# A change to a kernel

A Trainium2 kernel in Tile for eight cores. Each change is traced through the code before it is run; then its result is given, and at the end why.

## The inputs

From the reference program:

~~~python
D_MODEL = 1024
BATCH = 1
SEQ = 512
DEPTH = 2
N_MIXERS = 2
N_CONV = (DEPTH + 1) // 2
N_ATTN = DEPTH // 2
CONV_WIDTH = 31
N_HEADS = 16
HEAD_DIM = D_MODEL // N_HEADS
BLOCK_Q = 128
PEER_HEADS = 8
PEER_DQ = 256
PEER_DQH = PEER_DQ // 2
N_KEYS = 128
N_EXPERTS = N_KEYS * N_KEYS
PEER_TOPK = 16
PEER_CHUNK = 128
ADA_CHUNKS = 6
EPS = 1e-6
kernel_name = 'hybrid_conv_stickbreak_peer_adaln'
_drawn_inputs = setup_float32
def setup_float32(seed: int = 0) -> dict:
    key = jax.random.key(0)
    ks = jax.random.split(key, 24)
    D = D_MODEL
    n = jax.random.normal
    f = jnp.float32
    inv = D ** -0.5
    return {
        'x': n(ks[0], (BATCH, SEQ, D), f),
        'c': n(ks[1], (BATCH, D), f),
        'ada_w': n(ks[2], (DEPTH, D, ADA_CHUNKS * D), f) * (0.5 * inv),
        'ada_b': n(ks[3], (DEPTH, ADA_CHUNKS * D), f) * 0.01,
        'norm_mix_g': 1.0 + 0.02 * n(ks[4], (DEPTH, D), f),
        'norm_ffn_g': 1.0 + 0.02 * n(ks[5], (DEPTH, D), f),
        'cv_w_in': n(ks[6], (N_CONV, D, 2 * D), f) * inv,
        'cv_b_in': n(ks[7], (N_CONV, 2 * D), f) * 0.01,
        'cv_w_dw': n(ks[8], (N_CONV, CONV_WIDTH, D), f) * CONV_WIDTH ** -0.5,
        'cv_b_dw': n(ks[9], (N_CONV, D), f) * 0.01,
        'cv_ln_g': 1.0 + 0.02 * n(ks[10], (N_CONV, D), f),
        'cv_ln_b': n(ks[11], (N_CONV, D), f) * 0.01,
        'cv_w_out': n(ks[12], (N_CONV, D, D), f) * inv,
        'cv_b_out': n(ks[13], (N_CONV, D), f) * 0.01,
        'sb_w_qkv': n(ks[14], (N_ATTN, D, 3 * N_HEADS * HEAD_DIM), f) * inv,
        'sb_w_o': n(ks[15], (N_ATTN, N_HEADS * HEAD_DIM, D), f) * (N_HEADS * HEAD_DIM) ** -0.5,
        'pk_w_q': n(ks[16], (DEPTH, D, PEER_HEADS * PEER_DQ), f) * inv,
        'pk_keys': n(ks[17], (DEPTH, PEER_HEADS, 2, N_KEYS, PEER_DQH), f) * PEER_DQH ** -0.5,
        'pk_u': n(ks[18], (DEPTH, N_EXPERTS, D), f) * inv,
        'pk_v': n(ks[19], (DEPTH, N_EXPERTS, D), f),
        'final_g': 1.0 + 0.02 * n(ks[20], (D,), f),
    }
def setup_float32(seed=0):
    import zlib
    import numpy as np
    out = dict(_drawn_inputs(seed))
    spreads = {}
    factors = {'norm_mix_g': 2.736,
     'cv_b_in': 4.221,
     'cv_b_dw': 3.205,
     'cv_ln_g': 2.922,
     'cv_ln_b': 4.126,
     'cv_b_out': 3.014,
     'final_g': 2.939}
    for name, (base, spread) in spreads.items():
        noise = np.random.default_rng([zlib.crc32(name.encode()), seed]).standard_normal(out[name].shape)
        drawn = base * np.exp(spread * noise) if base else spread * noise
        out[name] = __import__('jax').numpy.asarray(drawn.astype(out[name].dtype))
    for name, factor in factors.items():
        out[name] = (out[name] * factor).astype(out[name].dtype)
    return out
def setup_inputs():
    return {k: jnp.asarray(v).astype(jnp.bfloat16) for k, v in setup_float32(0).items()}
~~~

## The kernel

This version passes the check below. Parts that the changes do not touch are left out, as marked.

~~~python
from concourse import mybir
import concourse.bass as bass
BF = mybir.dt.bfloat16
F16 = mybir.dt.float16
F32 = mybir.dt.float32
I32 = mybir.dt.int32
ALU = mybir.AluOpType
ACTF = mybir.ActivationFunctionType
AX = mybir.AxisListType
ET = mybir.EngineType
S8 = ("core_a", "core_b", "hbm")
GROUPS = [list(range(8))]
EPS = 1e-6
NEG = -3.0e38
SYNC = mybir.DependencyInfo(mybir.DependencyClass.Sync, mybir.DependencyReason.DATA)
def input_shard_spec():
    return {
        "c": (None, S8),
        "ada_w": (None, S8, None),
        "cv_w_dw": (None, None, S8),
        "cv_b_dw": (None, S8),
        "pk_w_q": (None, None, S8),
        "pk_keys": (None, S8, None, None, None),
# ... lines 24 to 26 left out
def kernel(tc, ins, outs):
    nc = tc.nc
    out = outs[0]
    V, A, P, T, SP = nc.vector, nc.scalar, nc.gpsimd, nc.tensor, nc.sync
    pid = SP.partition_id()
    with (
        tc.sbuf_pool(name="c", bufs=1) as cp,
        tc.sbuf_pool(name="big", bufs=1) as big,
        tc.psum_pool(name="psum", bufs=8) as pp,
    ):
        def psum(dt=F32, n=None):
            return pp.tile([128, n or (512 if dt == F32 else 1024)], dt, name="ps", tag="ps")
        def exchange(dst, src, **kw):
            with tc.collective(replica_groups=GROUPS, shared_outs=[dst], sems=1) as cc:
                inc = cc.remote_dma_broadcast_einops(dst, src, remote_sem=cc.sems[0], **kw)
                cc.wait_inc(cc.sems[0], inc, acquire=[dst], expected_ns=2500)
        def reduce_exchange(dst, src, pattern):
            with tc.collective(replica_groups=GROUPS, shared_ins=[src], shared_outs=[dst], sems=1) as cc:
                inc = cc.remote_dma_broadcast_einops(dst, src, remote_sem=cc.sems[0], reduce=pattern, op=ALU.add)
                cc.wait_inc(cc.sems[0], inc, acquire=[dst], acquire_for_writing=[src], expected_ns=2500)
        def bc(ap, shape, axis):
            return ap.unsqueeze(axis).to_broadcast(shape)
        flight = []
        def load(out_, in_, depth=2):
            i = SP.dma_start(out=out_, in_=in_)
            if len(flight) >= depth:
                tc.add_manual_dep(i.ins, flight[-depth].ins.name, SYNC, reason="bound the loads in flight")
            flight.append(i)
            return i
        vg = cp.tile([32, 128], BF, name="vg")
        vr = cp.tile([34, 128], BF, name="vr")
        vw = cp.tile([32, 128], BF, name="vw")
        cT = cp.tile([128, 1], BF, name="cT")
# ... lines 60 to 70 stand in the diff
            A.dma_start(out=vg[16:32, :], in_=ins["norm_ffn_g"].rearrange("l (r q) -> (l r) q", q=128))
        ada = [big.tile([128, 6144], BF, name=f"ada{l}", offset=81920 + 12288 * l) for l in range(2)]
        def load_ada(l, *parts):
            for i in parts:
# ... lines 75 to 92 stand in the diff
        def load_wo(m, src):
            wo[m] = big.tile([128, 8, 1024], BF, name=f"wo{m}", offset=65536)
            for k in range(8):
                load(wo[m][:, k, :], src[128 * k:128 * k + 128, :], depth=2 if m else 3)
# ... lines 97 to 105 stand in the diff
                load(nat[l, a][:], ins["pk_u"][l, 128 * a:128 * a + 128, :], depth=2 if l else 3)
        def load_v(l):
            for a in range(16):
# ... lines 109 to 115 stand in the diff
        load_routing(0)
        load_u(0, *range(5, 16))
        load_ada(1, *range(6))
        onesf = cp.tile([128, 128], F32, name="onesf")
        P.memset(onesf[:], 1.0)
        id16 = cp.tile([128, 128], F16, name="id16")
        P.affine_select(out=id16[:], in_=onesf[:], pattern=[[-1, 128]], compare_op=ALU.is_equal, fill=0.0, base=0, channel_multiplier=1)
        idb = cp.tile([128, 128], BF, name="idb")
        V.tensor_copy(idb[:], id16[:])
        mean16 = cp.tile([128, 128], F16, name="mean16")
# ... lines 126 to 131 stand in the diff
        va = cp.tile([128, 128], F32, name="va")
        vc = cp.tile([128, 34], F32, name="vc")
        vwc = cp.tile([128, 32], F32, name="vwc")
        gmix = [va[:, 8 * l:8 * l + 8] for l in range(2)]
        gffn = [va[:, 16 + 8 * l:24 + 8 * l] for l in range(2)]
        lng, lnb, bout, fing = vc[:, 0:8], vc[:, 8:16], vc[:, 16:24], vc[:, 24:32]
        bin0, bin1, wdw, bdw = vc[:, 32:33], vc[:, 33:34], vwc[:, 0:31], vwc[:, 31:32]
        SH = [128, 8, 32]
        def flat(ap):
            return ap.rearrange("p a b -> p (a b)")
        def rsqrt(y, v, n):
            t = cp.tile([128, n], F32, name=f"nt{n}", tag=f"nt{n}", bufs=2)
            w = cp.tile([128, n], F32, name=f"nw{n}", tag=f"nw{n}", bufs=2)
            V.tensor_scalar(out=y.bitcast(I32), in0=v.bitcast(I32), scalar1=-0.5, scalar2=1597463007.0, op0=ALU.mult, op1=ALU.add)
            V.tensor_tensor(out=t[:], in0=y, in1=y, op=ALU.mult)
            V.tensor_scalar(out=y, in0=y, scalar1=0.37480021, scalar2=None, op0=ALU.mult)
            V.tensor_tensor(out=t[:], in0=t[:], in1=v, op=ALU.mult)
            V.scalar_tensor_tensor(out=w[:], in0=t[:], scalar=-3.337006270686025, in1=t[:], op0=ALU.add, op1=ALU.mult)
            V.scalar_tensor_tensor(out=y, in0=w[:], scalar=5.005098142192727, in1=y, op0=ALU.add, op1=ALU.mult)
        M = [None, None]
        msums = {}
        def mod_sums(l, j0, j1, i0=None, i1=None):
            i0, i1 = (j0, j1) if i0 is None else (i0, i1)
            pm = psum()
            if (l, j0) not in msums:
                msums[l, j0] = cp.tile([128, 8 * (j1 - j0)], F32, name=f"ms{l}{j0}")
            for b in range(8 * i0, 8 * i1):
                T.matmul(pm[:, b:b + 1], ada[l][:, 128 * b:128 * b + 128], ca[:], start=b == 8 * i0, stop=True, skip_group_check=True)
            (V.tensor_copy if j0 else A.copy)(msums[l, j0][:, 8 * (i0 - j0):8 * (i1 - j0)], pm[:, 8 * i0:8 * i1])
# ... lines 161 to 164 left out
        def mod_use(l, j0, j1):
            mg = msums[l, j0]
            if j0 == 0:
                M[l] = cp.tile([128, 6, 8], F32, name=f"m{l}")
            m = M[l][:, j0:j1, :]
            V.tensor_reduce(out=flat(m), in_=mg[:].rearrange("p r j -> p j r"), axis=AX.X, op=ALU.add)
            V.tensor_tensor(out=flat(m), in0=flat(m), in1=va[:, 32 + 48 * l + 8 * j0:32 + 48 * l + 8 * j1], op=ALU.add)
            for (j, g) in ((1, gmix[l]), (4, gffn[l])):
                if j0 <= j < j1:
                    V.scalar_tensor_tensor(out=M[l][:, j, :], in0=M[l][:, j, :], scalar=1.0, in1=g, op0=ALU.add, op1=ALU.mult)
        def mod(l, name):
            return M[l][:, ("b1", "a1", "g1", "b2", "a2", "g2").index(name), :]
        kT = {}
        def transpose_keys(l):
            kT[l] = cp.tile([128, 2, 128], BF, name="kT")
            ps = psum(BF)
            for c in range(2):
                T.transpose(ps[:, 128 * c:128 * c + 128], kn[l][:, c, :], idb[:])
            V.tensor_copy(flat(kT[l][:]), ps[:, 0:256])
        def transpose_u(l, *tiles):
            for a in tiles:
                UT[l, a] = big.tile([128, 1024], BF, name=f"UT{l}{a}", offset=(RB if l else RA) + 2048 * a)
                ps = psum(BF)
                for c in range(8):
# ... lines 189 to 202 stand in the diff
        xa = [cp.tile(SH, F32, name=f"xa{h}") for h in range(2)]
        hall = [None, None]
        def residual(h, pz, g, j0, j1, square=None):
            n = j1 - j0
            d = cp.tile([128, 8, 32], F32, name=f"dres{h}")
            V.tensor_tensor(out=d[:, j0:j1, :], in0=pz[:, 0:32 * n].rearrange("p (a b) -> p a b", b=32), in1=bc(g[:, j0:j1], [128, n, 32], 2), op=ALU.mult)
            V.tensor_tensor(out=xres[h][:, j0:j1, :], in0=xres[h][:, j0:j1, :], in1=d[:, j0:j1, :], op=ALU.add)
            if square is A:
                A.activation(flat(sqx[h][:, j0:j1, :]), flat(xres[h][:, j0:j1, :]), ACTF.Square)
            else:
                V.tensor_tensor(out=sqx[h][:, j0:j1, :], in0=xres[h][:, j0:j1, :], in1=xres[h][:, j0:j1, :], op=ALU.mult)
        def project_residual(h, src, w, g1, square=None):
            pj = psum()
            for j in range(8):
# ... lines 217 to 227 stand in the diff
            t = cp.tile([128, 8, 256], F16, name=f"hall{h}")
            exchange(t[:], flat(hm[:]), repeat="R p f -> S p R f")
            v = t[:].rearrange("p r (c t) -> p r c t", t=32)
# ... lines 231 to 281 stand in the diff
            if k0 == 0:
                dw[h] = psum()
            pc = dw[h]
            for k in range(k0, k1):
                T.matmul(pc[:, 0:256], diag[:, k, :], u[:, 256 * h + 2 + k:256 * h + 258 + k], start=k == 0, stop=k == 30)
            if k1 < 31:
                return
            cvs = cp.tile([128, 256], F16, name=f"cvs{h}")
            A.activation(cvs[:], pc[:, 0:256], ACTF.Identity, bias=bdw)
            cvr[h] = cp.tile(SH, F16, name=f"cvr{h}")
            exchange(cvr[h][:], cvs[:].rearrange("p (s t) -> p s t", t=32), rearrange="R p S f -> S p R f")
        xsT = {}
        def conv_residual_in(h):
            ps = psum(BF)
            xsT[h] = ps
            for k in range(8):
                T.transpose(ps[:, 32 * k:32 * k + 32], xs[h][:, 128 * k:128 * k + 128], idb[0:32, 0:32])
        def conv_residual_add(h):
            ps = xsT[h]
            V.tensor_tensor(out=xres[h][:], in0=ps[:, 0:256].rearrange("p (a b) -> p a b", b=32), in1=bc(gb[:], SH, 2), op=ALU.add)
        xc, yh = {}, {}
        def conv_ln_mean(h):
            pmu = psum()
            for k in range(8):
                T.matmul(pmu[:, 0:32], mean16[:], cvr[h][:, k, :], start=k == 0, stop=k == 7)
            xc[h] = xa[h]
            V.tensor_tensor(out=xc[h][:], in0=cvr[h][:], in1=bc(pmu[:, 0:32], SH, 1), op=ALU.subtract)
# ... lines 309 to 315 stand in the diff
            ysg = cp.tile(SH, F32, name=f"dres{h}")
            A.activation(flat(ysg[:]), flat(xc[h][:]), ACTF.Sigmoid)
            yh[h] = cp.tile(SH, F16, name=f"hm{h}")
            V.tensor_tensor(out=yh[h][:], in0=xc[h][:], in1=ysg[:], op=ALU.mult)
        iota7 = cp.tile([128, 128], I32, name="iota7")
        code = cp.tile([128, 2, 69], I32, name="code")
        iotan = cp.tile([128, 128, 16], F16, name="iotan")
        nones = cp.tile([128, 128], F16, name="nones")
        ntri = cp.tile([128, 128], F16, name="ntri")
        cmask = cp.tile([128, 128], F16, name="cmask")
        nmask = cp.tile([128, 128], F16, name="nmask")
        def late_constants():
            P.iota(iota7[:], pattern=[[1, 128]], base=0, channel_multiplier=0)
            P.iota(code[:, :, 0:32], pattern=[[0, 2], [16, 2], [1, 16]], base=0, channel_multiplier=0)
            P.iota(code[:, :, 32:47], pattern=[[0, 2], [16, 3], [1, 5]], base=32, channel_multiplier=0)
            P.iota(code[:, :, 47:69], pattern=[[0, 2], [16, 11], [1, 2]], base=80, channel_multiplier=0)
            for g in range(4):
                P.iota(iotan[:, 32 * g:32 * g + 32, :], pattern=[[1, 32], [0, 16]], base=32 * g, channel_multiplier=0, allow_small_or_imprecise_dtypes=True)
            P.memset(nones[:], -1.0)
            P.affine_select(out=ntri[:], in_=nones[:], pattern=[[-1, 128]], compare_op=ALU.is_ge, fill=0.0, base=0, channel_multiplier=1)
            P.affine_select(out=cmask[:], in_=onesf[:], pattern=[[1, 128]], compare_op=ALU.is_gt, fill=0.0, base=0, channel_multiplier=-1)
            P.tensor_scalar(out=nmask[:], in0=cmask[:], scalar1=1.0, scalar2=60000.0, op0=ALU.subtract, op1=ALU.mult)
        sk, tops, best, rt, RT, onehot, act, gr, yr = {}, {}, {}, {}, {}, {}, {}, {}, {}
        def scores(l, h, fill):
            pq = psum()
            for c in range(2):
                for k in range(8):
                    T.matmul(pq[:, 256 * c:256 * c + 256], wq[l][:, k, 128 * c:128 * c + 128], hall[h](k), start=k == 0, stop=k == 7)
            qT = cp.tile([128, 2, 256], F16, name=f"qT{h}")
            A.copy(flat(qT[:]), pq[:])
            fill()
            sk[h] = cp.tile([128, 4, 128], F32, name=f"sk{h}")
            pss = psum()
            for i in range(2):
                for c in range(2):
                    T.matmul(pss[:, 256 * i + 128 * c:256 * i + 128 * c + 128], qT[:, c, 128 * i:128 * i + 128], kT[l][:, c, :], start=True, stop=True)
# ... lines 352 to 354 left out
        def choose(l, h):
# ... lines 356 to 364 left out
            for (i0, ni, nj, s0) in ((0, 2, 16, 0), (2, 3, 5, 32), (5, 11, 2, 47)):
                shp = [128, 2, ni, nj]
                V.tensor_tensor(
                    out=cand[:, :, s0:s0 + ni * nj].rearrange("p h (i j) -> p h i j", j=nj),
                    in0=bc(tops[:, :, 0, i0:i0 + ni], shp, 3), in1=bc(tops[:, :, 1, 0:nj], shp, 2), op=ALU.add)
# ... lines 370 to 383 left out
            V.tensor_tensor(out=df[:], in0=best[:], in1=best[:, :, 0:1].to_broadcast([128, 2, 16]), op=ALU.subtract)
            ex = cp.tile([128, 2, 16], F32, name=f"ex{h}")
            A.activation(flat(ex[:]), flat(df[:]), ACTF.Exp)
            rk = cp.tile([128, 2, 32], I32, name=f"rk{h}")
            bi = flat(best[:]).bitcast(I32)
# ... lines 389 to 396 left out
            for c in range(2):
                V.tensor_tensor(out=ohr[c][:], in0=ohr[c][:], in1=bc(tif[:, :, c, :], shp, 3), op=ALU.mult)
            zs = cp.tile([128, 2], F32, name=f"zs{h}")
            V.tensor_reduce(out=zs[:], in_=ex[:], axis=AX.X, op=ALU.add)
            for c in range(2):
                with nc.allow_low_precision(reason="sum of one nonzero integer below 128"):
                    V.tensor_reduce(out=rt[h][:, 1 + c, :].rearrange("p (h k) -> p h k", k=16), in_=ohr[c][:].rearrange("p h r k -> p h k r"), axis=AX.X, op=ALU.add)
            rz = cp.tile([128, 2], F32, name=f"rz{h}")
            V.reciprocal(rz[:], zs[:])
            V.tensor_tensor(out=rt[h][:, 0, :].rearrange("p (a b) -> p a b", b=16), in0=ex[:], in1=bc(rz[:], [128, 2, 16], 2), op=ALU.mult)
        def send_choices(l, h):
            pr = psum(F16)
            for v in range(3):
                for i in range(2):
                    T.transpose(pr[0:16, 0:768].rearrange("p (s v t) -> p s v t", v=3, t=32)[:, 4 * i:4 * i + 4, v, :], rt[h][:, v, 16 * i:16 * i + 16], id16[:])
            rs16 = cp.tile([16, 8, 96], F16, name="rs16")
            V.tensor_copy(flat(rs16[:]), pr[0:16, 0:768])
            RT[h] = cp.tile([128, 96], F16, name=f"RT{h}")
            exchange(RT[h][:], rs16[:], rearrange="R k S f -> S (R k) f")
        def onehots(l, h):
            gate, i1v, i2v = RT[h][:, 0:32], RT[h][:, 32:64], RT[h][:, 64:96]
            i1i = cp.tile([128, 2, 32], I32, name="i1i")
            ob = [cp.tile([128, 128, 16], F16, name="ob", tag="ob", bufs=2) for _ in range(2)]
# ... lines 420 to 431 left out
            V.tensor_tensor(out=olo[:], in0=olo[:], in1=bc(gate, [128, 8, 32], 1), op=ALU.mult)
            for p in range(2):
                if p:
                    V.tensor_tensor(out=ob[p][:], in0=iotan[:], in1=bc(i2v[:, 16:32], shp, 1), op=ALU.is_equal)
                oa = cp.tile(shp, F16, name="oa", tag="oa", bufs=2)
# ... lines 437 to 441 left out
        def gates(l, h, p):
            ob, oa = onehot[h, p]
# ... lines 444 to 462 left out
        def weigh(l, h):
            for a in range(0, 16, 2):
                for b in range(2):
                    av = act[h][:, a + b, :].rearrange("p (s q t) -> p s q t", q=2, t=16)
                    V.tensor_tensor(out=av, in0=av, in1=gr[h][:, :, :, a + b, :].rearrange("p q s t -> p s q t"), op=ALU.mult)
        def expert_out(l, h, j, n, last):
            yp = yr[h, "out"] if (h, "out") in yr else None
            if yp is None:
                yp = cp.tile([128, 8, 4, 32], F16, name="yp", tag=f"yp{h}", bufs=1 + h)
                yr[h, "out"], yr[h, "j0"] = yp, j
            j0 = yr[h, "j0"]
            pv = psum()
            for b in range(n):
                for a in range(16):
                    T.matmul(pv[:, 256 * b:256 * b + 256], vt[l, a][:, 128 * (j + b):128 * (j + b) + 128], act[h][:, a, :], start=a == 0, stop=a == 15)
            eng = A.copy if j in ((0, 2, 6) if h == 0 else (2, 3, 6, 7)) else V.tensor_copy
            if l == 0:
                eng(yp[:, :, j - j0:j - j0 + n, :].rearrange("p s j t -> p j s t"), pv[:, 0:256 * n].rearrange("p (j s t) -> p j s t", s=8, t=32))
            else:
                for b in range(n):
                    dst = yp[:, :, j - j0 + b, :]
                    y = pv[:, 256 * b:256 * b + 256].rearrange("p (s t) -> p s t", t=32)
                    g2 = mod(1, "g2")[:, j + b:j + b + 1]
                    if eng == A.copy:
                        A.mul(dst, y, g2)
                    else:
                        V.tensor_scalar(out=dst, in0=y, scalar1=g2, scalar2=None, op0=ALU.mult)
            if last:
# ... lines 491 to 493 left out
                if summed:
                    t = cp.tile([128, 32 * m], F16, name=f"yq{h}", tag=f"yq{h}", bufs=2)
                    reduce_exchange(t[:], src, "R p S f -> S p f")
                else:
                    t = cp.tile([128, 8, 32 * m], F16, name=f"yr{h}", tag=f"yr{h}", bufs=2)
# ... lines 499 to 501 left out
        def reduce_out(l, h, j0):
            t, m, summed = yr[h, "in", j0]
            pz = t
            if not summed:
                pz = psum()
                for r in range(8):
                    T.matmul(pz[:, 0:32 * m], id16[:], t[:, r, :], start=r == 0, stop=r == 7)
            residual(h, pz, mod(l, "g2"), j0, j0 + m)
        qk, vv, zt, spt, et = {}, {}, {}, {}, {}
        wqkv = cp.tile([128, 8, 384], BF, name="wqkv")
        attn_off = [98304]
        def attn_tile(cols, name):
            t = big.tile([128, cols], F16, name=name, offset=attn_off[0])
            attn_off[0] += 2 * cols
            return t
        def attn_qkv(h):
            pq = psum()
            for s in range(2):
                for k in range(8):
                    T.matmul(pq[:, 256 * s:256 * s + 256], wqkv[:, k, 128 * s:128 * s + 128], hall[h](k), start=k == 0, stop=k == 7)
            qk[h] = attn_tile(512, f"qk{h}")
            A.mul(qk[h][:, 0:256], pq[:, 0:256], 0.125)
            V.tensor_copy(qk[h][:, 256:512], pq[:, 256:512])
            pv = psum()
            for k in range(8):
                T.matmul(pv[:, 0:256], wqkv[:, k, 256:384], hall[h](k), start=k == 0, stop=k == 7)
            vT = cp.tile([128, 256], F16, name="vT")
            A.copy(vT[:], pv[:, 0:256])
            pt = psum(F16)
            for i in range(2):
                T.transpose(pt[:, 128 * i:128 * i + 128], vT[:, 128 * i:128 * i + 128], id16[:])
# ... lines 533 to 537 left out
        def attn_scores(h, hd):
            lo = 64 * hd
            for b, bl in enumerate(blocks(h)):
                z = psum()
                zt[h, hd, b] = z
                w = bl[-1][1] + bl[-1][2]
                for (s, c0, n, t0) in bl:
                    T.matmul(z[:, c0:c0 + n], qk[s // 2][lo:lo + 64, 256 + 128 * (s % 2):384 + 128 * (s % 2)], qk[h][lo:lo + 64, t0:t0 + n], start=c0 == 0, stop=True, skip_group_check=True)
                sp = attn_tile(w, f"sp{h}{hd}{b}")
                spt[h, hd, b] = sp
                A.activation(sp[:], z[:, 0:w], ACTF.Softplus)
                if w == 384:
                    dg = sp[:].rearrange("p (a b) -> p a b", b=128)[:, 0:3:2, :]
                    V.tensor_tensor(out=dg, in0=dg, in1=bc(cmask[:], [128, 2, 128], 1), op=ALU.mult)
        def attn_sums(h, hd):
            flatb = [(b, x) for b, bl in enumerate(blocks(h)) for x in bl]
            for n1, (b, (s, c0, n, t0)) in enumerate(flatb):
                z = zt[h, hd, b]
                own = s >= 2 * h
                if own:
                    T.matmul(z[:, c0:c0 + 128], id16[:], nmask[:], start=False, stop=False, skip_group_check=True)
                for (b2, (s2, c2, n2, t2)) in flatb[n1:]:
                    T.matmul(z[:, c0 + t2 - t0:c0 + n], (ntri if s2 == s else nones)[:], spt[h, hd, b2][:, c2:c2 + n2], start=False, stop=s2 == 2 * h + 1, skip_group_check=True)
            for b, bl in enumerate(blocks(h)):
# ... lines 562 to 564 left out
                A.activation(e[:], zt[h, hd, b][:, 0:w], ACTF.Exp)
        orr = {}
        def attn_values(h):
            oT = cp.tile([128, 256], F16, name=f"cvs{h}")
            for hd in range(2):
                lo = 64 * hd
                po = psum()
                flatb = [(b, x) for b, bl in enumerate(blocks(h)) for x in bl]
                for n1, (b, (s, c0, n, t0)) in enumerate(flatb):
                    T.matmul(po[lo:lo + 64, t0:256], vv[s // 2][:, 128 * (s % 2) + lo:128 * (s % 2) + lo + 64], et[h, hd, b][:, c0:c0 + n], start=n1 == 0, stop=n1 == len(flatb) - 1, skip_group_check=True)
                V.tensor_copy(oT[lo:lo + 64, :], po[lo:lo + 64, 0:256])
            orr[h] = cp.tile(SH, F16, name=f"cvr{h}")
            exchange(orr[h][:], oT[:].rearrange("p (s t) -> p s t", t=32), rearrange="R p S f -> S p R f")
        pfin = {}
# ... lines 579 to 588 stand in the diff
            for j in range(4):
                SP.dma_start(out=fgt[32 * j:32 * j + 32, :, :], in_=ins["final_g"][:].rearrange("(q j p) -> j q p", j=4, p=128)[j].unsqueeze(0).to_broadcast([32, 2, 128]))
        def output_begin(h):
            for q in range(2):
                pfin[h, q] = psum()
                T.matmul(pfin[h, q][:, 0:128], flat(xres[h][:, 4 * q:4 * q + 4, :]), idf[:], start=True, stop=False, skip_group_check=True)
        def output_add(h, j0):
            t, m, summed = yr[h, "in", j0]
            q, lo = j0 // 4, 32 * (j0 % 4)
            dst = pfin[h, q][lo:lo + 32 * m, 0:128]
            for r in range(1 if summed else 8):
                T.matmul(dst, t[:] if summed else t[:, r, :], id16[:], start=False, stop=True, skip_group_check=True)
        fss = {}
        def output_squares(h, q):
            if q == 0:
                fss[h] = cp.tile([128, 2], F32, name=f"fss{h}")
            sq = cp.tile([128, 128], F32, name=f"fsq{h}", tag="junkf", bufs=1)
            A.activation(sq[:], pfin[h, q][:, 0:128], ACTF.Square, accum_out=fss[h][:, q:q + 1])
        def output(h):
            pm = psum()
            for q in range(2):
                T.matmul(pm[:, 0:1], flat(same[:]), fss[h][:, q:q + 1], start=q == 0, stop=q == 1)
            ve = cp.tile([128, 1], F32, name=f"fve{h}")
            V.tensor_scalar(out=ve[:], in0=pm[:, 0:1], scalar1=EPS, scalar2=None, op0=ALU.add)
            rs = cp.tile([128, 1], F32, name=f"frs{h}")
            P.tensor_tensor(out=rs[:], in0=ve[:], in1=epsc[:], op=ALU.pow)
            os_ = [cp.tile([128, 128], BF, name=f"os{h}{q}", tag=f"os{q}", bufs=1) for q in range(2)]
            oall = [big.tile([32, 8, 4, 128], BF, name=f"oall{h}{q}", offset=32768 + 16384 * h + 8192 * q) for q in range(2)]
            for q in range(2):
                V.scalar_tensor_tensor(out=os_[q][:], in0=pfin[h, q][:, 0:128], scalar=rs[:], in1=fgt[:, q, :], op0=ALU.mult, op1=ALU.mult)
            with tc.collective(replica_groups=GROUPS, shared_outs=[o[:] for o in oall], sems=2) as cc:
                inc = [cc.remote_dma_broadcast_einops(oall[q][:], os_[q][:], remote_sem=cc.sems[q], repeat="R (j t) f -> S t R j f", sizes={"t": 32}) for q in range(2)]
                for q in range(2):
                    cc.wait_inc(cc.sems[q], inc[q], acquire=[oall[q][:]], expected_ns=2500)
            for q in range(2):
                SP.dma_start(out=out[0, 256 * h:256 * h + 256, 512 * q:512 * q + 512].rearrange("(r t) d -> t r d", t=32), in_=oall[q][:].rearrange("t r j f -> t r (j f)"))
        def warm(n):
            ps = psum()
            for _ in range(n):
                T.matmul(ps[:, 0:128], mean16[:], mean16[:], start=True, stop=True)
        with tc.manual_schedule(engines={ET.PE}):
            with tc.manual_schedule(engines={ET.Activation, ET.DVE, ET.Pool}):
                V.tensor_tensor(out=ca[:], in0=csig[:], in1=cT[:], op=ALU.mult)
# ... lines 632 to 680 stand in the diff
            transpose_keys(0)
            def peer_start(l, hooks):
                scores(l, 0, lambda: expert_in(l, 0, 0))
                if 3 not in hooks or l:
                    choose(l, 0)
                for p in range(6):
                    if p:
                        expert_in(l, 0, p)
                    if p in hooks:
                        hooks[p]()
            def peer_front(l):
# ... lines 692 to 703 left out
                if l == 0:
                    mod_send(1, 0, 6)
                    mod_use(1, 0, 6)
# ... lines 707 to 729 left out
            def hook0():
                conv_ln_mean(1)
                transpose_u(0, 7)
            def hook1():
                conv_ln_norm(1)
                conv_ln_act(1)
                transpose_u(0, 8, 9)
            def hook2():
                transpose_u(0, 10, 11)
                project_residual(1, yh[1], wo[0], mod(0, "g1"))
            def hook3():
                normed_gather(1, mod(0, "a2"), mod(0, "b2"))
# ... lines 742 to 746 left out
            for k in range(3):
                load(wqkv[:, :, 128 * k:128 * k + 128], ins["sb_w_qkv"][0, :, bass.ds(pid * 128 + 1024 * k, 128)].rearrange("(k p) f -> p k f", p=128))
            load_wo(1, ins["sb_w_o"][0])
# ... lines 750 to 758 left out
            normed_gather(0, mod(1, "a1"), mod(1, "b1"))
# ... lines 760 to 774 left out
            normed_gather(1, mod(1, "a1"), mod(1, "b1"))
            transpose_u(1, 5)
            project_residual(0, orr[0], wo[1], mod(1, "g1"))
            transpose_u(1, 6, 7, 8)
            normed_gather(0, mod(1, "a2"), mod(1, "b2"))
# ... lines 780 to 785 left out
            def finish_attention():
                project_residual(1, orr[1], wo[1], mod(1, "g1"))
# ... lines 788 to 791 left out
            normed_gather(1, mod(1, "a2"), mod(1, "b2"))
# ... lines 793 to 815 left out
~~~

## The check

Each version is built for the chip and then run in the instruction-level simulator with its race detector on. The run must end, and the outputs must be finite and agree with the reference within bounds. A version can fail by a data race, a semaphore race, a deadlock, NaN or inf, wrong values, a read of memory that it has not written, or a refusal by the build. The simulator fills memory that was never written with NaN and refuses most reads of bytes that still belong to an earlier tile. Tile gives a tile its slot at its first write; tiles of one tag take their slots in the order in which the code first writes them, while other ready work may be reordered; a deadlock over slots is found when the kernel is built.

## Change 1, to the kernel above

~~~diff
--- before.py
+++ after.py
@@ -60,11 +60,11 @@
         def rows(ap):
             return ap.rearrange("(r q) -> r q", q=128)
         A.dma_start(out=cT[:], in_=ins["c"][0, :].rearrange("(p o) -> p o", o=1))
-        A.dma_start(out=vw[0:31, :], in_=ins["cv_w_dw"][0])
-        A.dma_start(out=vw[31:32, :], in_=ins["cv_b_dw"][0:1, :])
         csig = cp.tile([128, 1], F32, name="csig")
         adab = cp.tile([96, 128], BF, name="adab")
         with tc.manual_schedule(engines={ET.Activation}):
+            A.dma_start(out=vw[0:31, :], in_=ins["cv_w_dw"][0])
+            A.dma_start(out=vw[31:32, :], in_=ins["cv_b_dw"][0:1, :])
             A.activation(csig[:], cT[:], ACTF.Sigmoid)
             A.dma_start(out=adab[:], in_=ins["ada_b"].rearrange("l (r q) -> (l r) q", q=128))
             A.dma_start(out=vg[0:16, :], in_=ins["norm_mix_g"].rearrange("l (r q) -> (l r) q", q=128))
@@ -75,18 +75,22 @@
                 load(ada[l][:, 1024 * i:1024 * i + 1024], ins["ada_w"][l, :, 1024 * i:1024 * i + 1024], depth=3)
         xt = [cp.tile([128, 2, 1024], BF, name=f"xt{h}", tag="ob", bufs=2) for h in range(2)]
         win = big.tile([128, 8, 256], BF, name="win", offset=24576)
+        winm = big.tile([128, 8, 256], F16, name="winm", offset=61440)
         xs = [big.tile([32, 1024], BF, name=f"xs{h}", offset=28672 + 2048 * h) for h in range(2)]
-        for h in range(2):
+        def load_x(h):
             for i in range(2):
                 load(xt[h][:, i, :], ins["x"][0, 256 * h + 128 * i:256 * h + 128 * i + 128, :], depth=3)
-            if h == 0:
-                load_ada(0, 0, 1)
+        load_ada(0, 0, 1)
+        load_x(0)
+        for g in (1, 0):
+            for k in (0, 4):
+                load(win[:, k:k + 4, 128 * g:128 * g + 128], ins["cv_w_in"][0, 128 * k:128 * k + 512, bass.ds(pid * 128 + 1024 * g, 128)].rearrange("(k p) f -> p k f", p=128), depth=3)
+            if g == 1:
                 SP.dma_start(out=vr[32:34, :], in_=ins["cv_b_in"][0].rearrange("(g q) -> g q", q=1024)[:, bass.ds(pid * 128, 128)])
-                for g in (1, 0):
-                    for k in (0, 4):
-                        load(win[:, k:k + 4, 128 * g:128 * g + 128], ins["cv_w_in"][0, 128 * k:128 * k + 512, bass.ds(pid * 128 + 1024 * g, 128)].rearrange("(k p) f -> p k f", p=128), depth=3)
                 for (r0, v) in ((0, ins["cv_ln_g"][0, :]), (8, ins["cv_ln_b"][0, :]), (16, ins["cv_b_out"][0, :]), (24, ins["final_g"][:])):
                     SP.dma_start(out=vr[r0:r0 + 8, :], in_=rows(v))
+        P.memset(winm[:, 0, 0:1], 0.0)
+        load_x(1)
         load_ada(0, 2, 3, 4, 5)
         wo, wq, kn, nat, vt, UT = {}, {}, {}, {}, {}, {}
         RA, RB = 0, 32768
@@ -97,9 +101,9 @@
         def load_routing(l):
             wq[l] = cp.tile([128, 8, 256], BF, name="wq")
             for k in (0, 4):
-                load(wq[l][:, k:k + 4, :], ins["pk_w_q"][l, 128 * k:128 * k + 512, :].rearrange("(k p) f -> p k f", p=128))
+                load(wq[l][:, k:k + 4, :], ins["pk_w_q"][l, 128 * k:128 * k + 512, :].rearrange("(k p) f -> p k f", p=128), depth=2 if l else 3)
             kn[l] = cp.tile([128, 2, 128], BF, name="kn")
-            load(kn[l][:], ins["pk_keys"][l, 0].rearrange("c n d -> n c d"))
+            SP.dma_start(out=kn[l][:], in_=ins["pk_keys"][l, 0].rearrange("c n d -> n c d"))
         def load_u(l, *tiles):
             for a in tiles:
                 nat[l, a] = big.tile([128, 1024], BF, name=f"nat{l}{a}", offset=(RA if l else RB) + 2048 * a)
@@ -109,7 +113,7 @@
                 vt[l, a] = big.tile([128, 1024], BF, name=f"vt{l}{a}", offset=(RA if l else RB) + 2048 * a)
                 load(vt[l, a][:], ins["pk_v"][l, 128 * a:128 * a + 128, :])
         for h in range(2):
-            load(xs[h][:], ins["x"][0, bass.ds(pid * 32 + 256 * h, 32), :], depth=3)
+            SP.dma_start(out=xs[h][:], in_=ins["x"][0, bass.ds(pid * 32 + 256 * h, 32), :])
         load_u(0, 0)
         load_wo(0, ins["cv_w_out"][0])
         load_u(0, 1, 2, 3, 4)
@@ -126,6 +130,8 @@
         V.memset(mean16[:], 1.0 / 1024.0)
         meanb = cp.tile([128, 128], BF, name="meanb")
         V.memset(meanb[:], 1.0 / 1024.0)
+        epsc = cp.tile([128, 1], F32, name="epsc")
+        P.memset(epsc[:], -0.5)
         u = cp.tile([128, 544], F16, name="u")
         V.memset(u[:, 0:32], 0.0)
         ca = cp.tile([128, 1], F16, name="ca")
@@ -189,14 +195,17 @@
                     T.transpose(ps[:, 128 * c:128 * c + 128], nat[l, a][:, 128 * c:128 * c + 128], idb[:])
                 eng = V.tensor_copy if a in ((0, 11, 13, 15) if l else (2, 4, 6, 8)) else A.copy
                 eng(UT[l, a][:], ps[:])
-        def rstd_of(h, sqb):
+        def rstd_of(h, sqb, eng=None):
             pv = psum()
             for k in range(8):
                 T.matmul(pv[:, 0:32], meanb[:], sqb[:, k, :], start=k == 0, stop=k == 7)
             ve = cp.tile([128, 32], F32, name=f"ve{h}")
             V.tensor_scalar(out=ve[:], in0=pv[:, 0:32], scalar1=EPS, scalar2=None, op0=ALU.add)
             rs = cp.tile([128, 32], F32, name=f"rs{h}")
-            rsqrt(rs[:], ve[:], 32)
+            if eng is P:
+                P.tensor_tensor(out=rs[:], in0=ve[:], in1=epsc[:].to_broadcast([128, 32]), op=ALU.pow)
+            else:
+                rsqrt(rs[:], ve[:], 32)
             return rs
         xres = [cp.tile(SH, F32, name=f"xres{h}") for h in range(2)]
         sqx = [cp.tile(SH, BF, name=f"sqx{h}") for h in range(2)]
@@ -217,11 +226,11 @@
                 for k in range(8):
                     T.matmul(pj[:, 32 * j:32 * j + 32], w[:, k, 128 * j:128 * j + 128], src[:, k, :], start=k == 0, stop=k == 7)
             residual(h, pj, g1, 0, 8, square)
-        def normed_gather(h, a, b, mid=None):
+        def normed_gather(h, a, b, mid=None, eng=None):
             V.tensor_tensor(out=xa[h][:], in0=xres[h][:], in1=bc(a, SH, 2), op=ALU.mult)
             if mid:
                 mid()
-            r = rstd_of(h, sqx[h])
+            r = rstd_of(h, sqx[h], eng)
             V.tensor_tensor(out=xa[h][:], in0=xa[h][:], in1=bc(r[:], SH, 1), op=ALU.mult)
             hm = cp.tile(SH, F16, name=f"hm{h}")
             V.tensor_tensor(out=hm[:], in0=xa[h][:], in1=bc(b, SH, 2), op=ALU.add)
@@ -231,51 +240,60 @@
             hall[h] = lambda c: v[:, :, c, :]
         ssq = cp.tile([128, 4], F32, name="ssq")
         rst = cp.tile([128, 4], F32, name="rst")
-        xn = [cp.tile([128, 2, 1024], F16, name=f"xn{h}", tag="oa", bufs=2) for h in range(2)]
-        xT = [big.tile([128, 8, 256], F16, name=f"xT{h}", offset=16384 + 4096 * h) for h in range(2)]
+        fr = [cp.tile([128, 7, 128], F32, name=f"fr{h}", tag="oa", bufs=2) for h in range(2)]
+        bb = cp.tile([128, 2], F32, name="bb")
+        b1h = cp.tile([128, 8], F16, name="b1h")
+        xT = [big.tile([128, 8, 256], BF, name=f"xT{h}", offset=16384 + 4096 * h) for h in range(2)]
         diag = big.tile([128, 31, 128], BF, name="diag", offset=106496)
         gb = cp.tile([128, 8], F32, name="gb")
         def conv_norm(h):
             junk = [cp.tile([128, 1024], F16, name="junk", tag="gs", bufs=2) for _ in range(2)]
             s = ssq[:, 2 * h:2 * h + 2]
-            A.activation(junk[0][:], xt[h][:, 0, :], ACTF.Square, accum_out=s[:, 0:1])
-            V.tensor_tensor_reduce(out=junk[1][:], in0=xt[h][:, 1, :], in1=xt[h][:, 1, :], scale=1.0, scalar=0.0, op0=ALU.mult, op1=ALU.add, accum_out=s[:, 1:2])
+            A.activation(junk[0][:], xt[h][:, 0, :], ACTF.Square, scale=1.0 / 32.0, accum_out=s[:, 0:1])
+            V.tensor_tensor_reduce(out=junk[1][:], in0=xt[h][:, 1, :], in1=xt[h][:, 1, :], scale=1.0 / 1024.0, scalar=0.0, op0=ALU.mult, op1=ALU.add, accum_out=s[:, 1:2])
         def conv_rstd(h):
             s = ssq[:, 2 * h:2 * h + 2]
-            V.tensor_scalar(out=s, in0=s, scalar1=1.0 / 1024.0, scalar2=EPS, op0=ALU.mult, op1=ALU.add)
-            r = rst[:, 2 * h:2 * h + 2]
-            rsqrt(r, s, 2)
-        def conv_scale(h):
-            r = rst[:, 2 * h:2 * h + 2]
+            P.tensor_scalar(out=s, in0=s, scalar1=EPS, scalar2=None, op0=ALU.add)
+            P.tensor_tensor(out=rst[:, 2 * h:2 * h + 2], in0=s, in1=epsc[:].to_broadcast([128, 2]), op=ALU.pow)
+        def conv_rows(h):
+            ps = psum()
             for i in range(2):
-                V.tensor_scalar(out=xn[h][:, i, :], in0=xt[h][:, i, :], scalar1=r[:, i:i + 1], scalar2=None, op0=ALU.mult)
-        xp = {}
+                V.tensor_scalar(out=fr[h][:, i, :], in0=idb[:], scalar1=rst[:, 2 * h + i:2 * h + i + 1], scalar2=None, op0=ALU.mult)
+                T.matmul(ps[:, 128 * i:128 * i + 128], onesf[:], fr[h][:, i, :], start=True, stop=True)
+            A.copy(fr[h][:, 2:4, :], ps[:, 0:256].rearrange("p (a b) -> p a b", b=128))
         def conv_transpose(h):
-            for (c0, c1) in ((0, 4), (4, 7), (7, 8)):
-                ps = psum(F16)
-                xp[h, c0] = ps
-                for c in range(c0, c1):
-                    for i in range(2):
-                        T.transpose(ps[:, 256 * (c - c0) + 128 * i:256 * (c - c0) + 128 * i + 128], xn[h][:, i, 128 * c:128 * c + 128], id16[:])
-        def conv_modulate(h):
-            for (c0, c1) in ((4, 7), (0, 4), (7, 8)):
-                for c in range(c0, c1):
-                    a1, b1 = mod(0, "a1"), mod(0, "b1")
-                    pslice = xp[h, c0][:, 256 * (c - c0):256 * (c - c0) + 256]
-                    if c0 == 4:
-                        A.activation(xT[h][:, c, :], pslice, ACTF.Identity, bias=b1[:, c:c + 1], scale=a1[:, c:c + 1])
-                    else:
-                        V.tensor_scalar(out=xT[h][:, c, :], in0=pslice, scalar1=a1[:, c:c + 1], scalar2=b1[:, c:c + 1], op0=ALU.mult, op1=ALU.add)
-        def conv_in(h, mid=None):
-            pga = psum()
-            for g in (1, 0):
-                if g == 0 and mid:
-                    mid()
-                for n1, k in enumerate((0, 4, 1, 5, 2, 3, 6, 7)):
-                    T.matmul(pga[:, 256 * g:256 * g + 256], win[:, k, 128 * g:128 * g + 128], xT[h][:, k, :], start=n1 == 0, stop=n1 == 7)
-            sg = cp.tile([128, 256], F32, name=f"dres{h}")
-            A.activation(sg[:], pga[:, 256:512], ACTF.Sigmoid, bias=bin1)
-            V.scalar_tensor_tensor(out=u[:, 32 + 256 * h:288 + 256 * h], in0=pga[:, 0:256], scalar=bin0, in1=sg[:], op0=ALU.add, op1=ALU.mult)
+            for i, eng in ((0, A.copy), (1, V.tensor_copy)):
+                ps = psum(BF)
+                for c in range(8):
+                    T.transpose(ps[:, 128 * c:128 * c + 128], xt[h][:, i, 128 * c:128 * c + 128], idb[:])
+                eng(xT[h][:, :, 128 * i:128 * i + 128], ps[:].rearrange("p (c t) -> p c t", t=128))
+        def conv_weights(g):
+            for k in range(8):
+                s = slice(128 * g, 128 * g + 128)
+                if k % 4 == 3:
+                    A.mul(winm[:, k, s], win[:, k, s], mod(0, "a1")[:, k:k + 1])
+                else:
+                    V.tensor_scalar(out=winm[:, k, s], in0=win[:, k, s], scalar1=mod(0, "a1")[:, k:k + 1], scalar2=None, op0=ALU.mult)
+        def conv_bias():
+            V.tensor_copy(b1h[:], mod(0, "b1"))
+            ps = psum()
+            for g in range(2):
+                for k in range(8):
+                    T.matmul(ps[:, g:g + 1], win[:, k, 128 * g:128 * g + 128], b1h[:, k:k + 1], start=k == 0, stop=k == 7)
+            V.tensor_tensor(out=bb[:], in0=ps[:, 0:2], in1=vc[:, 32:34], op=ALU.add)
+        pg = {}
+        def conv_in(h, g):
+            pg[g] = psum()
+            for n1, k in enumerate((0, 1, 2, 4, 5, 3, 6, 7)):
+                T.matmul(pg[g][:, 0:256], winm[:, k, 128 * g:128 * g + 128], xT[h][:, k, :], start=n1 == 0, stop=n1 == 7)
+        def conv_scaled(h, g):
+            dst = flat(fr[h][:, 4:6, :]) if g else sg2[h]
+            V.tensor_tensor(out=dst, in0=pg[g][:, 0:256], in1=flat(fr[h][:, 2:4, :]), op=ALU.mult)
+            if g:
+                A.activation(dst, dst, ACTF.Sigmoid, bias=bb[:, 1:2])
+            else:
+                V.scalar_tensor_tensor(out=u[:, 32 + 256 * h:288 + 256 * h], in0=dst, scalar=bb[:, 0:1], in1=flat(fr[h][:, 4:6, :]), op0=ALU.add, op1=ALU.mult)
+        sg2 = [flat(fr[h][:, 0:2, :]) for h in range(2)]
         cvr = {}
         dw = {}
         def conv_dw(h, k0=0, k1=31):
@@ -309,7 +327,7 @@
             A.activation(flat(sqx[h][:]), flat(xc[h][:]), ACTF.Square)
             V.tensor_tensor(out=xc[h][:], in0=xc[h][:], in1=bc(lng, SH, 2), op=ALU.mult)
         def conv_ln_norm(h):
-            rs = rstd_of(h, sqx[h])
+            rs = rstd_of(h, sqx[h], None if h else P)
             V.tensor_tensor(out=xc[h][:], in0=xc[h][:], in1=bc(rs[:], SH, 1), op=ALU.mult)
         def conv_ln_act(h):
             V.tensor_tensor(out=xc[h][:], in0=xc[h][:], in1=bc(lnb, SH, 2), op=ALU.add)
@@ -579,10 +597,8 @@
         idf = big.tile([128, 128], F32, name="idf", offset=65536)
         same = big.tile([128, 4, 32], F32, name="same", offset=66048)
         fgt = big.tile([128, 2, 128], BF, name="fgt", offset=66560)
-        epsc = cp.tile([128, 1], F32, name="epsc")
         def output_constants():
             P.affine_select(out=idf[:], in_=onesf[:], pattern=[[-1, 128]], compare_op=ALU.is_equal, fill=0.0, base=0, channel_multiplier=1)
-            P.memset(epsc[:], -0.5)
             V.tensor_reduce(out=same[:, 0, :], in_=idf[:].rearrange("p (j t) -> p t j", t=32), axis=AX.X, op=ALU.add)
             V.tensor_scalar(out=same[:, 0, :], in0=same[:, 0, :], scalar1=1.0 / 1024.0, scalar2=None, op0=ALU.mult)
             V.tensor_copy(same[:, 1:4, :], bc(same[:, 0, :], [128, 3, 32], 1))
@@ -632,49 +648,60 @@
                 ps = psum(BF)
                 T.transpose(ps[:, 0:32], vw[:], idb[0:32, 0:32])
                 V.tensor_copy(vwc[:], ps[:, 0:32])
-                conv_norm(0)
                 mod_sums(0, 0, 2)
                 mod_send(0, 0, 2)
+                for k in range(8):
+                    V.tensor_scalar(out=diag[:, k, :], in0=idb[:], scalar1=wdw[:, k:k + 1], scalar2=None, op0=ALU.mult)
                 ps = psum(BF)
                 T.transpose(ps[:, 0:32], vg[:], idb[0:32, 0:32])
                 T.transpose(ps[:, 32:128], adab[:], idb[0:96, 0:96])
+                conv_norm(0)
                 A.copy(va[:], ps[:, 0:128])
-                warm(12)
+                conv_transpose(0)
                 conv_rstd(0)
-                conv_scale(0)
-                conv_transpose(0)
-                for k in range(15, 31, 4):
+                for k in range(19, 31, 4):
                     P.tensor_tensor(out=diag[:, k:k + 4, :], in0=bc(idb[:], [128, 4, 128], 1), in1=bc(wdw[:, k:k + 4], [128, 4, 128], 2), op=ALU.mult)
+                mod_use(0, 0, 2)
+                conv_weights(1)
+                conv_rows(0)
                 ps = psum(BF)
                 T.transpose(ps[:, 0:34], vr[:], idb[0:34, 0:34])
-                warm(8)
-                mod_use(0, 0, 2)
-                conv_modulate(0)
                 V.tensor_copy(vc[:], ps[:, 0:34])
-                for k in range(15):
+                conv_in(0, 1)
+                conv_weights(0)
+                conv_bias()
+                conv_scaled(0, 1)
+                conv_in(0, 0)
+                for k in range(15, 19):
+                    A.mul(diag[:, k, :], idb[:], wdw[:, k:k + 1])
+                conv_scaled(0, 0)
+                for k in range(8, 15):
                     V.tensor_scalar(out=diag[:, k, :], in0=idb[:], scalar1=wdw[:, k:k + 1], scalar2=None, op0=ALU.mult)
-                conv_in(0)
+                conv_transpose(1)
                 conv_norm(1)
                 conv_rstd(1)
-                conv_scale(1)
                 conv_dw(0)
+                conv_rows(1)
                 late_constants()
-                conv_transpose(1)
-                conv_modulate(1)
+                conv_in(1, 1)
+                conv_scaled(1, 1)
+                conv_in(1, 0)
+                conv_scaled(1, 0)
                 mod_sums(0, 2, 6)
+                conv_residual_in(0)
+                conv_dw(1, 0, 10)
+                conv_ln_mean(0)
                 mod_send(0, 2, 6)
-                conv_residual_in(0)
-                conv_ln_mean(0)
-                conv_in(1, lambda: conv_ln_norm(0))
+                conv_dw(1, 10, 14)
+                conv_ln_norm(0)
+                conv_dw(1, 14, 20)
+                conv_ln_act(0)
                 transpose_u(0, 0)
-                conv_ln_act(0)
-                conv_dw(1, 0, 10)
                 mod_use(0, 2, 6)
                 V.tensor_tensor(out=gb[:], in0=bout, in1=mod(0, "g1"), op=ALU.mult)
                 conv_residual_add(0)
                 project_residual(0, yh[0], wo[0], mod(0, "g1"), A)
-                normed_gather(0, mod(0, "a2"), mod(0, "b2"), lambda: conv_dw(1, 10, 21))
-                conv_dw(1, 21, 31)
+                normed_gather(0, mod(0, "a2"), mod(0, "b2"), lambda: conv_dw(1, 20, 31), P)
             conv_residual_in(1)
             conv_residual_add(1)
             transpose_u(0, 1, 2, 3, 4, 5, 6)
~~~

### Trace

1. Hunks in the diff's order.
 - vw loads: the two `A.dma_start` into `vw` move inside the Activation manual block.
 - Load order: `winm` F16 at offset 61440 with an early one-column memset; `load_x(h)`; ada parts 0 and 1 first; win by halves.
 - `load_routing` depth 3 for layer 0; `kn` and `xs` loaded by plain `SP.dma_start`.
 - `epsc` moves up from the output section.
 - `rstd_of`, `normed_gather` and `conv_ln_norm` gain a Pool branch using `pow`.
 - `xn` goes; `fr` [128,7,128] F32 takes tag `oa`; `bb` and `b1h` are new; `xT` becomes BF. The conv input is rewritten as scaled weights, a bias, and a row of reciprocal roots.
 - The main sequence is reordered; diag taps are shared among V, A and P; `warm` calls go.

2. Bytes in `big`. `xT` takes 16384–24576, `win` 24576–28672, `xs` 28672–32768. `winm` is 8·256·2 = 4096 bytes, 61440–65536. `nat0a` starts at 32768 + 2048a, so `nat[0,14]` is 61440–63488 and `nat[0,15]` is 63488–65536: both lie exactly on `winm`. `wo0` starts at 65536 and is clear. Can a nat load land on live weights?

3. Tile gives a slot at the first write. `P.memset(winm[:, 0, 0:1], 0.0)` stands before `load_u(0, *range(5, 16))`, so `winm` owns the bytes first, and the loads of tiles 14 and 15 wait for its last reader, `conv_in(1, 0)`. Without the memset, nat would come first; with it, the order is `winm`, nat, later `vt`. The one zeroed column is overwritten by `conv_weights(1)` and `conv_weights(0)`, k = 0..7 in each half, before each half is read.

4. Does that wait make a cycle? The nat 14 load waits for `conv_in(1, 0)`, and loads behind it (nat 15, `load_ada(1, ...)`) wait through `flight[-depth]`. `conv_in(1, 0)` needs `winm`, thus `win`, `M[0]` and so ada parts 0 and 1, and `xT[1]` from `xt[1]`; all are loaded ahead of nat 14. wo, kn and wq also precede it. ada layer 1 is first used by later mod sums. SP is not in the printed manual blocks. The body of `mod_send` is left out, so its issuing queue is not visible; any SP work in it that is ready is not dependent on nat 14 by a printed line.

5. Flight bound. A load waits for the one `depth` back, always an earlier load. Taking `xs` and `kn` off the list removes only bounds, not data waits, as Tile tracks their readers. No semaphore is hand-written here.

6. Is every row of `vr` and `vw` written? `vr[32:34]` and the four groups at 0, 8, 16, 24 give 34 rows, issued once, under `if g == 1`. `vw` gets 0:31 and 31:32. Both are written in program order ahead of their transposes.

7. Statistics. ACT computes (x/32)² summed, which is the sum over 1024; DVE multiplies products by 1/1024. Each `ssq` column is then a mean of squares. Pool adds EPS, then raises to `epsc` = -0.5. `epsc` is memset before, outside the manual block; operands are SBUF F32, so Pool's lack of a PSUM port is not touched. In `rstd_of`, the PSUM read stays on V, `ve` and `rs` are SBUF. `pow` on Pool is already used in `output`, with the same dtypes; the differences are a step-0 second operand and more columns. Pool reads only its own partitions, and Tile places the semaphores.

8. `conv_rows(0)`: i = 0, `fr[:,0,:]` = idb × rst column 0, a diagonal; `onesf`ᵀ times it gives row t = rst[t] on every partition. i = 1 fills columns 128–255. Both operands are F32. Two start groups in one bank: the second start clears bits, not data, and the first has finished, as the Trainium skill's PSUM page says for `first_mm`. `A.copy` puts 256 tokens in `fr[:,2:4]`.

9. `conv_transpose`: eight BF transposes of 128 columns fill 1024 × 2 bytes, one bank. The output dtype matches the input, and pairs are aligned. The copy writes `xT[h][:, :, 128i:128i+128]` as (c t), so token index 128i + t agrees with step 8 and with the old layout. For i = 0 and 1 every column of `xT` is written.

10. Algebra. The old input was (x·r)·a1 + b1 through `win`. The new one is r·(winm·x) + win·b1 + bias. `winm[:,k,:]` uses `a1[:,k:k+1]`; row 128k+p matches `(k p) f -> p k f`. `bb[:,g]` adds `vc[:,32+g]`, which were `bin0` and `bin1`. The g = 1 half is passed through sigmoid with `bb[:,1:2]`, the g = 0 half adds `bb[:,0:1]` and multiplies: the old gate. Does rounding hurt? `winm` is about 2.7 × 0.03, in F16 range, and x stays in its own BF.

11. Order of new names. `mod_use(0,0,2)` precedes `conv_weights(1)`; `va` is copied before it; `vc` is copied before `conv_bias`. `sg2` is defined after `conv_scaled` but before any call. `pg[1]` for h = 0 is read by `conv_scaled(0,1)` before `conv_in(1,1)` replaces the name; `conv_in(0,0)` writes `pg[0]`. In `conv_scaled(h,0)`, `sg2` overwrites `fr[:,0:2]`, whose matmul readers came earlier; it reads `fr[:,2:4]` and `fr[:,4:6]`, both written.

12. Does a k order matter? (0,1,2,4,5,3,6,7) is a permutation of 0..7; start is the first, stop the last.

13. Diag taps: V 0–7 and 8–14, A 15–18, Pool at 19, 23, 27 by four to 30. All 31 precede `conv_dw(0)`. `u` columns 32–287 are written by `conv_scaled(0,0)`; `conv_dw(0)` reads to 287, and `conv_scaled(1,0)` writes 288–543. `conv_dw(1)` ranges 0–10, 10–14, 14–20, 20–31 cover 31 with one start and one stop.

14. PSUM slots. PE, ACT, DVE and Pool follow program order here, so a stall needs eight tiles whose readers come later. From `conv_residual_in(0)` the printed held tiles are `xsT[0]` and `dw[1]`; around them come `pmu`, the norm's `pv`, the UT bank and `pj`, each read at once. `dw[1]` ends in the `mid` call before `rstd_of` takes its bank. Six at most, fewer than eight.

15. Tags. `fr` is 3584 bytes against 4096 for `xn`, two tiles for two slots of `oa`, last used in `conv_scaled(1,0)`, before `onehots`. `xt` in `ob` ends at `conv_norm(1)`. `dres` now starts with `ysg` or `residual`. UT tiles 8–15 over `xT`, `win` and `xs` come in or after the hooks, behind their readers.

16. Weighing. No fault was met. The riskiest new access is `winm` on the bytes of `nat[0,14]` and `nat[0,15]`; the early `P.memset(winm[:, 0, 0:1], 0.0)` closes it by claiming the slot first. The remainder of doubt is in left-out `mod_send` lines and the slot wait on the load queue. The version is expected to pass.

Verdict before the run: it passes the check (chance of passing: 86 in 100).

### Result

The version passed the check.

## Why change 1 passed

A near version deadlocked:

~~~text
concourse.bass_interp.DeadlockException: Deadlock detected!
Tile kn_1755 (needed by I-1756, InstDMACopy from kernel.py::104) is waiting for a slot of tag 'kn' (without tag= or offset=, a tile's tag is its name) of pool 'c' (bufs=1); all of that tag's slots are held by kn_171.
Tile winm_229 (needed by I-328, InstActivation from kernel.py::273) is waiting for a slot of tag 'offset=61440 bytes=4096 bufs=1 align_bytes=32' of pool 'big' (bufs=1); live tiles on the bytes of that tag's free slots: nat014_191, nat015_193.
[cut]
~~~

From that version to this one:

~~~diff
--- before.py
+++ after.py
@@ -76,4 +76,5 @@
         xt = [cp.tile([128, 2, 1024], BF, name=f"xt{h}", tag="ob", bufs=2) for h in range(2)]
         win = big.tile([128, 8, 256], BF, name="win", offset=24576)
+        winm = big.tile([128, 8, 256], F16, name="winm", offset=61440)
         xs = [big.tile([32, 1024], BF, name=f"xs{h}", offset=28672 + 2048 * h) for h in range(2)]
         def load_x(h):
@@ -89,4 +90,5 @@
                 for (r0, v) in ((0, ins["cv_ln_g"][0, :]), (8, ins["cv_ln_b"][0, :]), (16, ins["cv_b_out"][0, :]), (24, ins["final_g"][:])):
                     SP.dma_start(out=vr[r0:r0 + 8, :], in_=rows(v))
+        P.memset(winm[:, 0, 0:1], 0.0)
         load_x(1)
         load_ada(0, 2, 3, 4, 5)
@@ -240,5 +242,4 @@
         rst = cp.tile([128, 4], F32, name="rst")
         fr = [cp.tile([128, 7, 128], F32, name=f"fr{h}", tag="oa", bufs=2) for h in range(2)]
-        winm = big.tile([128, 8, 256], F16, name="winm", offset=61440)
         bb = cp.tile([128, 2], F32, name="bb")
         b1h = cp.tile([128, 8], F16, name="b1h")
~~~

The rule is the check's: a slot goes to a tile at its first write. `winm` (8·256·2 = 4096 bytes at offset 61440) covers exactly `nat[0,14]` and `nat[0,15]`. `P.memset(winm[:, 0, 0:1], 0.0)` is written before `load_u(0, *range(5, 16))`, so `winm` takes the bytes first. The two loads then wait for its last reader, `conv_in(1, 0)`. That reader needs ada parts 0 and 1, `win` and `xt[1]`, all loaded ahead of tile 14.

The near version declared `winm` later and had no memset, so its first write was in `conv_weights`. By then both nat tiles held the bytes, as the message says: "live tiles on the bytes of that tag's free slots: nat014_191, nat015_193". The nat tiles are read by PE in `transpose_u`, which in the printed code starts after `conv_in`, while PE is kept in program order. `conv_in` waits for `winm`, so the transposes never run and the bytes are never freed. The `kn` wait is likely a consequence: `kn_171` is read by `transpose_keys(0)`, further down that same PE order. Moving the declaration only makes the name available to the memset; the memset's first write decides. The zeroed column is later overwritten by `conv_weights(0)` before it is read.

On a chip. No chip run of this version is shown, and a pass in the simulator leaves that open.

The trace in hindsight. The forecast was right. Two details were wrong, without changing the verdict. Step 3 names `conv_weights(1)` among the writers of the zeroed column, but column 0 lies in the g = 0 half, which only `conv_weights(0)` writes. Step 4 lets nat 15 and all of `load_ada(1, ...)` wait for nat 14 through `flight[-depth]`; with depth 3 nat 15 is bound to nat 12 and the first ada part to nat 13, and nat 15 waits for `winm` through its own bytes. Steps 2 and 3 decided it: the exact overlap of `winm` with tiles 14 and 15, and the memset as first write. The near version's deadlock confirms step 3's "Without the memset, nat would come first".

Step 4 rested in part on the left-out body of `mod_send`, and step 14's "Six at most" was not counted bank by bank; the pass settles, for the simulator, that neither causes a stall. It also settles step 10's question on rounding for these inputs.

To carry over. When a new tile is laid over bytes of tiles loaded early, find the first write of each in code order, then check whether the earlier owner's release stands behind an instruction that needs the later owner on an engine kept in order.
